# A change to a kernel

A Trainium2 kernel in Tile. Each change is traced through the code before it is run; then its result is given, and at the end why.

## The inputs

From the reference program:

~~~python
D_MODEL = 1024
BATCH = 1
SEQ = 512
DEPTH = 1
CHUNK = 64
D_POOL = D_MODEL // 2
POOL_WINDOWS = (2, 4, 8, 16)
POOL_GROUPS = len(POOL_WINDOWS)
POOL_GROUP_DIM = D_POOL // POOL_GROUPS
D_CONV = D_MODEL // 2
CONV_WIDTH = 3
D_IN = D_POOL + 3 * D_CONV + 2 * D_MODEL
N_KEYS = 128
N_EXPERTS = N_KEYS * N_KEYS
PEER_HEADS = 8
PEER_QUERY_DIM = 256
PEER_HALF = PEER_QUERY_DIM // 2
PEER_TOPK = 16
PEER_TOKEN_BLOCK = 128
RMS_EPS = 1e-6
kernel_name = "hybrid_pool_shortconv_peer_block"
_drawn_inputs = setup_inputs
def setup_inputs(seed: int = 0) -> dict:
    key = jax.random.key(seed)
    ks = jax.random.split(key, 16)
    f32 = jnp.float32
    nrm = lambda k, shape, s: jax.random.normal(k, shape, f32) * s
    L = DEPTH
    return {
        "x": nrm(ks[0], (BATCH, SEQ, D_MODEL), 1.0),
        "g_mix": 1.0 + nrm(ks[1], (L, D_MODEL), 0.02),
        "w_in": nrm(ks[2], (L, D_MODEL, D_IN), D_MODEL ** -0.5),
        "pool_group_w": nrm(ks[3], (L, POOL_GROUPS, POOL_GROUP_DIM, POOL_GROUP_DIM), POOL_GROUP_DIM ** -0.5),
        "pool_scale": 1.0 + nrm(ks[4], (L, D_POOL), 0.02),
        "conv_w": nrm(ks[5], (L, CONV_WIDTH, D_CONV), CONV_WIDTH ** -0.5),
        "w_branch_pool": nrm(ks[6], (L, D_POOL, D_MODEL), D_POOL ** -0.5),
        "w_branch_conv": nrm(ks[7], (L, D_CONV, D_MODEL), D_CONV ** -0.5),
        "w_out": nrm(ks[8], (L, D_MODEL, D_MODEL), D_MODEL ** -0.5),
        "g_ffn": 1.0 + nrm(ks[9], (L, D_MODEL), 0.02),
        "w_q": nrm(ks[10], (L, D_MODEL, PEER_HEADS * PEER_QUERY_DIM), D_MODEL ** -0.5),
        "sub_keys": nrm(ks[11], (L, PEER_HEADS, 2, N_KEYS, PEER_HALF), PEER_HALF ** -0.5),
        "expert_u": nrm(ks[12], (L, N_EXPERTS, D_MODEL), D_MODEL ** -0.5),
        "expert_v": nrm(ks[13], (L, N_EXPERTS, D_MODEL), PEER_HEADS ** -0.5),
        "g_final": 1.0 + nrm(ks[14], (D_MODEL,), 0.02),
    }
def setup_inputs(seed=0):
    import zlib
    import numpy as np
    out = dict(_drawn_inputs(seed))
    spreads = {}
    factors = {'pool_scale': 10.495, 'g_final': 23.853, 'g_ffn': 12.719}
    for name, (base, spread) in spreads.items():
        noise = np.random.default_rng([zlib.crc32(name.encode()), seed]).standard_normal(out[name].shape)
        drawn = base * np.exp(spread * noise) if base else spread * noise
        out[name] = __import__('jax').numpy.asarray(drawn.astype(out[name].dtype))
    for name, factor in factors.items():
        out[name] = (out[name] * factor).astype(out[name].dtype)
    return out
~~~

## The kernel

This version passes the check below.

~~~python
from contextlib import ExitStack
import concourse.bass as bass
import concourse.tile as tile
from concourse import mybir
from concourse._compat import with_exitstack
from concourse.masks import make_identity
F32 = mybir.dt.float32
F32R = mybir.dt.float32r
I32 = mybir.dt.int32
U32 = mybir.dt.uint32
AF = mybir.ActivationFunctionType
ALU = mybir.AluOpType
AX = mybir.AxisListType
P = 128
D = 1024
T = 512
NT = T // P
DC = D // P
H = 8
TOPK = 16
NK = 128
NC = 80
EPS = 1e-6
LOW = -3.0e38
KD = 3
TD = KD * P
U_NORM, U_HEAD, U_GATE, U_BUILD, U_END = 2, 1, 7, 6, 4
TG, IG = 32, 4
def f(ap):
    return ap.bitcast(F32)
@with_exitstack
def block_kernel(ctx: ExitStack, tc: tile.TileContext, io, out, dbg=None):
    nc = tc.nc
    dbg = dbg or {}
    def split(Hd, Ld, src, pool=False):
        nc.scalar.copy(Hd, src)
        (nc.gpsimd if pool else nc.vector).tensor_tensor(Ld, src, f(Hd), ALU.subtract)
    def mm3(o, lh, ll, rh, rl, first, last):
        nc.tensor.matmul(o, lh, rh, start=first, stop=False)
        nc.tensor.matmul(o, lh, rl, start=False, stop=False)
        nc.tensor.matmul(o, ll, rh, start=False, stop=last)
    psum = ctx.enter_context(tc.tile_pool(name="psum", bufs=1, space=bass.MemoryType.PSUM))
    def bank(i, dt=F32):
        return psum.tile([P, 512], dt, tag=f"b{i}", name=f"b{i}")
    ring = [0]
    def rbank(lo=0, hi=8):
        ring[0] += 1
        return bank(lo + ring[0] % (hi - lo))
    keep = ctx.enter_context(tc.tile_pool(name="keep", bufs=1))
    work = ctx.enter_context(tc.tile_pool(name="work", bufs=2))
    x1 = keep.tile([P, NT, D], F32, name="x1")
    for tb in range(NT):
        nc.sync.dma_start(x1[:, tb], io["x"][tb * P:(tb + 1) * P])
    gb = work.tile([P, D], F32, tag="gb", name="gb", bufs=1)
    nc.scalar.dma_start(gb, io["g_mix"][None, :].to_broadcast([P, D]))
    pscale = keep.tile([P, 4], F32, name="pscale")
    nc.scalar.dma_start(pscale, io["pool_scale"])
    cw = keep.tile([P, 12], F32, name="cw")
    nc.scalar.dma_start(cw, io["conv_w"])
    ident = keep.tile([P, P], F32, name="ident")
    make_identity(nc, ident)
    iota = keep.tile([P, P], F32, name="iota")
    nc.gpsimd.iota(iota, pattern=[[1, P]], base=0, channel_multiplier=0, allow_small_or_imprecise_dtypes=True)
    rcnt = keep.tile([P, 4, 16], F32, name="rcnt")
    for g, w in enumerate((2, 4, 8, 16)):
        nc.vector.tensor_scalar(rcnt[:, g], iota[:, :16], 1.0, float(w), op0=ALU.add, op1=ALU.min)
    nc.vector.reciprocal(rcnt, rcnt)
    rank0 = keep.tile([P, TOPK], F32, name="rank0")
    nc.vector.tensor_scalar(rank0, iota[:, :TOPK], 2.0, 1.0, op0=ALU.mult, op1=ALU.max)
    ones = keep.tile([P, NT * TOPK], U32, name="ones")
    nc.vector.memset(ones, 1)
    thirty = keep.tile([P, NT * TOPK], U32, name="thirty")
    nc.vector.memset(thirty, 30)
    def rms(x_tb, junk):
        st = work.tile([P, 4], F32, tag="rms", name="st", bufs=4)
        nc.scalar.activation(junk, x_tb, AF.Square, accum_out=st[:, 0:1])
        nc.vector.tensor_scalar(st[:, 1:2], st[:, 0:1], 1.0 / D, EPS, op0=ALU.mult, op1=ALU.add)
        nc.scalar.activation(st[:, 2:3], st[:, 1:2], AF.Sqrt)
        nc.vector.reciprocal(st[:, 2:3], st[:, 2:3])
        nc.vector.tensor_tensor(st[:, 3:4], st[:, 2:3], st[:, 2:3], ALU.mult)
        nc.vector.tensor_tensor(st[:, 3:4], st[:, 3:4], st[:, 1:2], ALU.mult)
        nc.vector.tensor_scalar(st[:, 3:4], st[:, 3:4], -0.5, 1.5, op0=ALU.mult, op1=ALU.add)
        nc.vector.tensor_tensor(st[:, 3:4], st[:, 3:4], st[:, 2:3], ALU.mult)
        return st[:, 3:4]
    def norm(tb, g, dst=None):
        xg = dst if dst is not None else work.tile([P, D], F32, tag="xg", name="xg", bufs=2)
        r = rms(x1[:, tb], xg)
        nc.vector.scalar_tensor_tensor(xg, x1[:, tb], r, g, op0=ALU.mult, op1=ALU.mult)
        return xg
    def norm_T(tb, xg, hH, hL, banks):
        ts = slice(tb * P, (tb + 1) * P)
        for q in range(2):
            b = banks[q] if banks else rbank()
            for c in range(4):
                nc.tensor.transpose(b[:, c * P:(c + 1) * P], xg[:, (4 * q + c) * P:(4 * q + c + 1) * P], ident)
            split(hH[:, 4 * q:4 * q + 4, ts], hL[:, 4 * q:4 * q + 4, ts], b.rearrange("p (c t) -> p c t", c=4))
    wpool = tc.alloc_tile_pool(name="wpool", bufs=2, side="right", reuse_waits="tile")
    fpool = tc.alloc_tile_pool(name="fpool", bufs=1, reuse_waits="tile")
    nw = [0]
    def load_w(src, n, m):
        raw = wpool.tile([P, n, m], F32, tag="raw", name="raw")
        wh = wpool.tile([P, n, m], F32R, tag="wh", name="wh")
        wl = wpool.tile([P, n, m], F32R, tag="wl", name="wl")
        nc.sync.dma_start(raw, src)
        nw[0] += 1
        split(wh, wl, raw, pool=nw[0] % 2 == 0)
        return wh, wl
    hH = keep.tile([P, DC, T], F32R, tag="hH", name="hH")
    hL = keep.tile([P, DC, T], F32R, tag="hL", name="hL")
    for tb in range(NT):
        norm_T(tb, norm(tb, gb), hH, hL, None)
    w_in = io["w_in"].rearrange("(k p) m -> p k m", p=P)
    def z_pair(col):
        return load_w(w_in[:, :, col:col + 256], DC, 256)
    def z_chunk(w, u):
        o = rbank()
        for k in range(DC):
            mm3(o, w[0][:, k, u * P:(u + 1) * P], w[1][:, k, u * P:(u + 1) * P], hH[:, k], hL[:, k], k == 0, k == DC - 1)
        return o
    pHL = fpool.tile([P, 2, 4, T], F32R, name="pHL")
    pH, pL = pHL[:, 0], pHL[:, 1]
    yH = fpool.tile([P, 4, T], F32R, name="yH")
    yL = fpool.tile([P, 4, T], F32R, name="yL")
    mH = fpool.tile([P, DC, T], F32R, name="mH")
    mL = fpool.tile([P, DC, T], F32R, name="mL")
    gw = wpool.tile([P, 4, P], F32, tag="raw", name="gw")
    nc.sync.dma_start(gw, io["pool_group_w"].rearrange("g c d -> c g d"))
    gwH = fpool.tile([P, 4, P], F32R, tag="sg", name="gwH", bufs=4)
    gwL = fpool.tile([P, 4, P], F32R, tag="sg", name="gwL", bufs=4)
    split(gwH, gwL, gw)
    for g, w in enumerate((2, 4, 8, 16)):
        if g % 2 == 0:
            wz = z_pair(g * P)
        z = z_chunk(wz, g % 2)
        u = fpool.tile([P, T], F32, tag="u", name="u", bufs=2)
        nc.scalar.copy(u, z)
        s = u
        step = 1
        while step < w:
            s2 = fpool.tile([P, T], F32, tag="s", name="s2", bufs=2)
            nc.vector.tensor_copy(s2[:, :step], s[:, :step])
            nc.vector.tensor_tensor(s2[:, step:], s[:, step:], s[:, :T - step], ALU.add)
            s, step = s2, step * 2
        p = fpool.tile([P, T], F32, tag="p", name="p", bufs=2)
        nc.vector.tensor_tensor(p[:, :16], s[:, :16], rcnt[:, g], ALU.mult)
        nc.vector.tensor_tensor(p[:, :16], p[:, :16], u[:, :16], ALU.subtract)
        nc.vector.scalar_tensor_tensor(p[:, 16:], s[:, 16:], 1.0 / w, u[:, 16:], op0=ALU.mult, op1=ALU.subtract)
        qH = fpool.tile([P, T], F32R, tag="sg", name="qH", bufs=4)
        qL = fpool.tile([P, T], F32R, tag="sg", name="qL", bufs=4)
        split(qH, qL, p)
        o = rbank()
        mm3(o, gwH[:, g], gwL[:, g], qH, qL, True, True)
        nc.scalar.activation(pH[:, g], o, AF.Copy, scale=pscale[:, g:g + 1])
        nc.vector.scalar_tensor_tensor(pL[:, g], o, pscale[:, g:g + 1], f(pH[:, g]), op0=ALU.mult, op1=ALU.subtract)
    for hf in range(2):
        wc = z_pair(512 + hf * 256)
        wv = z_pair(1536 + hf * 256)
        us = []
        for e in range(2):
            zc = z_chunk(wc, e)
            cs = fpool.tile([P, T], F32, tag="u", name="cs", bufs=2)
            nc.scalar.copy(cs, zc)
            us.append(cs)
        for e in range(2):
            zv = z_chunk(wv, e)
            up = fpool.tile([P, T + 2], F32, tag="up", name="up", bufs=2)
            nc.vector.memset(up[:, 0:2], 0.0)
            nc.vector.tensor_tensor(up[:, 2:], zv, us[e], ALU.mult)
            g = hf * 2 + e
            y = fpool.tile([P, T], F32, tag="s", name="y", bufs=2)
            nc.vector.tensor_scalar(y, up[:, 0:T], cw[:, g:g + 1], None, op0=ALU.mult)
            for k in (1, 2):
                nc.vector.scalar_tensor_tensor(y, up[:, k:k + T], cw[:, 4 * k + g:4 * k + g + 1], y, op0=ALU.mult, op1=ALU.add)
            us[e] = y
        wb = z_pair(1024 + hf * 256)
        for e in range(2):
            zb = z_chunk(wb, e)
            p = fpool.tile([P, T], F32, tag="p", name="yb", bufs=2)
            nc.vector.tensor_tensor(p, zb, us[e], ALU.mult)
            split(yH[:, hf * 2 + e], yL[:, hf * 2 + e], p)
    w_bp = io["w_branch_pool"].rearrange("(k p) m -> p k m", p=P)
    w_bc = io["w_branch_conv"].rearrange("(k p) m -> p k m", p=P)
    def branch(w, aH, aL, u):
        o = rbank()
        for k in range(4):
            mm3(o, w[0][:, k, u * P:(u + 1) * P], w[1][:, k, u * P:(u + 1) * P], aH[:, k], aL[:, k], k == 0, k == 3)
        return o
    for hf in range(4):
        sg = []
        for gate in range(2):
            w = z_pair(2048 + 1024 * gate + hf * 256)
            for e in range(2):
                z = z_chunk(w, e)
                s = fpool.tile([P, T], F32, tag="sg", name="sg", bufs=4)
                nc.scalar.activation(s, z, AF.Sigmoid)
                sg.append(s)
        wp_ = load_w(w_bp[:, :, hf * 256:(hf + 1) * 256], 4, 256)
        wc_ = load_w(w_bc[:, :, hf * 256:(hf + 1) * 256], 4, 256)
        for e in range(2):
            j = hf * 2 + e
            oa = branch(wp_, pH, pL, e)
            ob = branch(wc_, yH, yL, e)
            m = fpool.tile([P, T], F32, tag="p", name="m", bufs=2)
            t = fpool.tile([P, T], F32, tag="s", name="t", bufs=2)
            nc.vector.tensor_tensor(m, oa, sg[e], ALU.mult)
            nc.vector.tensor_tensor(t, ob, sg[2 + e], ALU.mult)
            nc.vector.tensor_tensor(m, m, t, ALU.add)
            split(mH[:, j], mL[:, j], m)
    w_o = io["w_out"].rearrange("(k p) m -> p k m", p=P)
    gb2 = work.tile([P, D], F32, tag="gb", name="gb2", bufs=1)
    nc.sync.dma_start(gb2, io["g_ffn"][None, :].to_broadcast([P, D]))
    hn = keep.tile([P, NT - KD, D], F32, name="hn")
    h2H = keep.tile([P, DC, T], F32R, tag="hH", name="h2H")
    h2L = keep.tile([P, DC, T], F32R, tag="hL", name="h2L")
    def w_out_block(wo, tb, cols):
        o = rbank()
        ts = slice(tb * P, (tb + 1) * P)
        for k in range(DC):
            w = wo[k // 4]
            mm3(o, mH[:, k, ts], mL[:, k, ts], w[0][:, k % 4], w[1][:, k % 4], k == 0, k == DC - 1)
        nc.vector.tensor_tensor(x1[:, tb, cols], o, x1[:, tb, cols], ALU.add)
    def load_wo(hf):
        cols = slice(hf * 512, (hf + 1) * 512)
        return [load_w(w_o[:, 4 * q:4 * q + 4, cols], 4, 512) for q in range(2)], cols
    wo, cols = load_wo(0)
    for tb in range(NT):
        w_out_block(wo, tb, cols)
    wo, cols = load_wo(1)
    xgs = []
    for tb in range(NT):
        w_out_block(wo, tb, cols)
        if tb >= 1:
            norm_T(tb - 1, xgs[tb - 1], h2H, h2L, None)
        xgs.append(norm(tb, gb2, hn[:, tb - KD] if tb >= KD else None))
    if "x1" in dbg:
        nc.sync.dma_start(dbg["x1"].rearrange("(n p) d -> p n d", p=P), x1)
    fpool.release()
    upool = tc.alloc_tile_pool(name="upool", bufs=2, reuse_waits="tile")
    qpool = tc.alloc_tile_pool(name="qpool", bufs=1, reuse_waits="tile")
    n_ahead = U_NORM + H * U_HEAD + U_GATE + (TD // 4 - 1) // U_BUILD + 1 + U_END
    dram = ctx.enter_context(tc.tile_pool(name="dram", bufs=1, space=bass.MemoryType.DRAM))
    Gd = dram.tile([TD // TG, P, NK, TG], F32, name="Gd")
    Ad = dram.tile([n_ahead, P, TD], F32, name="Ad")
    raws, us, hid = {}, {}, {}
    nu = [0]
    def u_load(i):
        if i < NK:
            raws[i] = upool.tile([P, DC, P], F32, tag="ur", name="ur", bufs=3)
            nc.sync.dma_start(raws[i], io["expert_ut"][i])
    def u_high(i):
        if i < NK:
            us[i] = [upool.tile([P, DC, P], F32R, tag=f"u{x}", name=f"u{x}", bufs=3) for x in "HL"]
            nc.scalar.copy(us[i][0], raws[i])
    def u_low(i, eng):
        if i < NK:
            eng.tensor_tensor(us[i][1], raws.pop(i), f(us[i][0]), ALU.subtract)
    def u_split(i, eng):
        u_high(i)
        u_low(i, eng)
    def u_mm(i):
        o = bank(i % 2)
        uH, uL = us.pop(i)
        for c in range(DC):
            mm3(o[:, :TD], uH[:, c], uL[:, c], h2H[:, c, :TD], h2L[:, c, :TD], c == 0, c == DC - 1)
        return o
    def u_act(i, o):
        a = upool.tile([P, TD], F32, tag="a", name="a", bufs=3)
        nc.scalar.activation(a, o[:, :TD], AF.Gelu)
        if i < n_ahead:
            nc.scalar.dma_start(Ad[i], a)
        else:
            hid[i] = a
    def u_tick(n=1, eng=nc.gpsimd):
        for _ in range(n):
            i = nu[0]
            nu[0] += 1
            u_load(i + 3)
            u_high(i + 2)
            if eng is not None:
                u_low(i + 2, eng)
            u_act(i, u_mm(i))
    ms = tc.manual_schedule()
    ms.__enter__()
    for i in range(3):
        u_load(i)
    for i in range(2):
        u_split(i, nc.vector)
    skT = qpool.tile([P, 2 * H, NK], F32, name="skT")
    nc.sync.dma_start(skT, io["sub_keys_t"])
    w_q = io["w_q"].rearrange("(k p) m -> p k m", p=P)
    tv = qpool.tile([P, NT, 2 * H, TOPK], F32, name="tv")
    ti = qpool.tile([P, NT, 2 * H, TOPK], U32, name="ti")
    fv = qpool.tile([P, NT, H, TOPK], F32, name="fv")
    fp = qpool.tile([P, NT, H, TOPK], U32, name="fp")
    key = [qpool.tile([P, NT, H, TOPK], F32, name=f"key{s}") for s in range(2)]
    def top16(vals, idx, src, scratch):
        lo, hi = slice(0, 8), slice(8, 16)
        for tb in order:
            nc.vector.max(vals[:, tb, lo], src[:, tb])
        for tb in order:
            nc.vector.max_index(idx[:, tb, lo], vals[:, tb, lo], src[:, tb])
        for tb in order:
            nc.vector.match_replace(scratch[:, tb], vals[:, tb, lo], src[:, tb], LOW)
        for tb in order:
            nc.vector.max(vals[:, tb, hi], scratch[:, tb])
        for tb in order:
            nc.vector.max_index(idx[:, tb, hi], vals[:, tb, hi], scratch[:, tb])
    order = [NT - 1 - i for i in range(NT)]
    cands = {}
    def load_q(h):
        raw = wpool.tile([P, DC, 256], F32, tag="raw", name="raw")
        wh = wpool.tile([P, DC, 256], F32R, tag="wh", name="wh")
        wl = wpool.tile([P, DC, 256], F32R, tag="wl", name="wl")
        nc.sync.dma_start(raw, w_q[:, :, h * 256:(h + 1) * 256])
        split(wh, wl, raw, pool=True)
        return wh, wl
    def queries(w, s):
        o = bank(2 + s)
        for k in range(DC):
            mm3(o, w[0][:, k, s * P:(s + 1) * P], w[1][:, k, s * P:(s + 1) * P], h2H[:, k], h2L[:, k], k == 0, k == DC - 1)
        q = qpool.tile([P, T], F32, tag="q", name="q", bufs=2)
        nc.scalar.copy(q, o)
        return q
    def best_keys(q, h, s):
        n = 2 * h + s
        o = bank(4 + s)
        for tb in range(NT):
            nc.tensor.matmul(o[:, tb * P:(tb + 1) * P], q[:, tb * P:(tb + 1) * P], skT[:, n], start=True, stop=True)
        sc = qpool.tile([P, NT, NK], F32, tag="sc", name="sc", bufs=2)
        nc.scalar.copy(sc, o.rearrange("p (n k) -> p n k", n=NT))
        sc2 = qpool.tile([P, NT, NK], F32, tag="sc2", name="sc2", bufs=1)
        top16(tv[:, :, n], ti[:, :, n], sc, sc2)
    def candidates(h):
        cand = qpool.tile([P, NT, NC], F32, tag="cand", name="cand", bufs=1)
        c0, a0, na, nb = 0, 0, 2, 16
        while a0 < TOPK:
            dst = cand[:, :, c0:c0 + na * nb].rearrange("p n (a b) -> p n a b", a=na)
            nc.gpsimd.tensor_tensor(dst, tv[:, :, 2 * h, a0:a0 + na][:, :, :, None].to_broadcast([P, NT, na, nb]),
                                    tv[:, :, 2 * h + 1, None, :nb].to_broadcast([P, NT, na, nb]), ALU.add)
            c0, a0 = c0 + na * nb, a0 + na
            na, nb = a0, nb // 2
        cands[h] = cand
    eqs = {}
    def best_pairs(h):
        cand = cands.pop(h)
        c2 = qpool.tile([P, NT, NC], F32, tag="c2", name="c2", bufs=1)
        top16(fv[:, :, h], fp[:, :, h], cand, c2)
        dk = [qpool.tile([P, NT, TOPK], U32, tag=f"dk{k}", name=f"dk{k}", bufs=1) for k in range(5)]
        t_, m_, q_, x_, b_ = dk
        p_ = fp[:, :, h]
        cst = lambda c: c.rearrange("p (n k) -> p n k", n=NT)
        af = qpool.tile([P, NT, TOPK], F32, tag="af", name="af", bufs=1)
        nc.vector.tensor_scalar(t_, p_, 4, None, op0=ALU.logical_shift_right)
        nc.vector.tensor_scalar(q_, p_, 15, None, op0=ALU.bitwise_and)
        nc.vector.tensor_scalar(m_, t_, 1, None, op0=ALU.max)
        nc.vector.tensor_tensor(b_, cst(thirty), m_, ALU.logical_shift_right)
        nc.vector.tensor_tensor(b_, q_, b_, ALU.bitwise_and)
        nc.vector.tensor_scalar(m_, m_, -1, 5, op0=ALU.mult, op1=ALU.add)
        nc.vector.tensor_tensor(x_, q_, m_, ALU.logical_shift_right)
        nc.vector.tensor_tensor(t_, cst(ones), t_, ALU.logical_shift_left)
        nc.vector.scalar_tensor_tensor(af, x_, 2.0, t_, op0=ALU.mult, op1=ALU.add)
        full = [P, NT, TOPK, TOPK]
        for s, (r, tab) in enumerate(((af, rank0), (b_, iota))):
            eq = qpool.tile(full, F32, tag=f"eq{s}", name="eq", bufs=1)
            nc.vector.tensor_tensor(eq, r[:, :, :, None].to_broadcast(full),
                                    tab[:, None, None, :TOPK].to_broadcast(full), ALU.is_equal)
            tf = qpool.tile([P, NT, TOPK], F32, tag="tf", name="tf", bufs=2)
            nc.vector.tensor_copy(tf, ti[:, :, 2 * h + s])
            eqs[h, s] = (eq, tf)
    def pair_mults(h):
        full = [P, NT, TOPK, TOPK]
        for s in range(2):
            eq, tf = eqs[h, s]
            nc.gpsimd.tensor_tensor(eq, eq, tf[:, :, None, :].to_broadcast(full), ALU.mult)
    def pair_keys(h):
        for s in range(2):
            nc.vector.tensor_reduce(key[s][:, :, h], eqs.pop((h, s))[0], AX.X, ALU.add)
    w = load_q(0)
    u_tick(U_NORM)
    norm_T(NT - 1, xgs[NT - 1], h2H, h2L, (bank(6), bank(7)))
    for h in range(H):
        q0 = queries(w, 0)
        if h > 0:
            best_keys(q1, h - 1, 1)
            candidates(h - 1)
        w_next = load_q(h + 1) if h + 1 < H else None
        q1 = queries(w, 1)
        best_keys(q0, h, 0)
        if h > 1:
            pair_keys(h - 2)
        if h > 0:
            best_pairs(h - 1)
        u_tick(U_HEAD)
        if h > 0:
            pair_mults(h - 1)
        w = w_next
    best_keys(q1, H - 1, 1)
    u_tick()
    candidates(H - 1)
    u_tick()
    pair_keys(H - 2)
    best_pairs(H - 1)
    u_tick(2)
    pair_mults(H - 1)
    u_tick(U_GATE - 4)
    gate = qpool.tile([P, NT, H, TOPK], F32, tag="sc2", name="gate", bufs=1)
    zs = qpool.tile([P, NT, H], F32, tag="dk0", name="zs", bufs=1)
    nc.vector.tensor_tensor(gate, fv, fv[:, :, :, 0:1].to_broadcast([P, NT, H, TOPK]), ALU.subtract)
    nc.scalar.activation(gate, gate, AF.Exp)
    nc.vector.tensor_reduce(zs, gate, AX.X, ALU.add)
    nc.vector.reciprocal(zs, zs)
    nc.vector.tensor_tensor(gate, gate, zs[:, :, :, None].to_broadcast([P, NT, H, TOPK]), ALU.mult)
    pair_keys(H - 1)
    cols = [upool.tile([P, KD, P], F32, name=f"col{s}", bufs=1) for s in range(3)]
    for s, src in enumerate((key[0], key[1], gate)):
        b = bank(2 + s)
        for tb in range(KD):
            nc.tensor.transpose(b[:, tb * P:(tb + 1) * P], src[:, tb].rearrange("p h k -> p (h k)"), ident)
        nc.scalar.copy(cols[s].rearrange("p n t -> p (n t)"), b[:, :TD])
    gidx = upool.tile([P, NT - KD, P], I32, name="gidx", bufs=1)
    ggate = upool.tile([P, NT - KD, P], F32, name="ggate", bufs=1)
    for tb in range(KD, NT):
        nc.vector.scalar_tensor_tensor(gidx[:, tb - KD], key[0][:, tb].rearrange("p h k -> p (h k)"), float(NK),
                                       key[1][:, tb].rearrange("p h k -> p (h k)"), op0=ALU.mult, op1=ALU.add)
        nc.vector.tensor_copy(ggate[:, tb - KD], gate[:, tb].rearrange("p h k -> p (h k)"))
    if "gate" in dbg:
        for nm, tl in (("gate", gate), ("key0", key[0]), ("key1", key[1])):
            nc.sync.dma_start(dbg[nm].rearrange("(n p) d -> p n d", p=P), tl.rearrange("p n h k -> p n (h k)"))
    wpool.release()
    qpool.release()
    opool = tc.alloc_tile_pool(name="opool", bufs=4, reuse_waits="tile")
    spool = tc.alloc_tile_pool(name="spool", bufs=3, side="right", reuse_waits="tile")
    for n in range(TD // 4):
        tb, t0 = divmod(4 * n, P)
        if n % U_BUILD == 0:
            u_tick(1, None)
        if 4 * n % TG == 0:
            stage = spool.tile([P, NK, TG], F32, tag="stage", name="stage")
        if n % U_BUILD == U_BUILD - 2:
            u_low(nu[0] + 1, nc.vector)
        b = bank(2 + n % 6)
        oi = opool.tile([P, 4, P], F32, tag="oi", name="oi")
        full = [P, 4, P]
        nc.vector.tensor_tensor(oi, iota[:, None, :].to_broadcast(full),
                                cols[0][:, tb, t0:t0 + 4][:, :, None].to_broadcast(full), ALU.is_equal)
        oj = opool.tile([P, 4, P], F32, tag="oj", name="oj")
        nc.vector.tensor_tensor(oj, iota[:, None, :].to_broadcast(full),
                                cols[1][:, tb, t0:t0 + 4][:, :, None].to_broadcast(full), ALU.is_equal)
        nc.gpsimd.tensor_tensor(oj, oj, cols[2][:, tb, t0:t0 + 4][:, :, None].to_broadcast(full), ALU.mult)
        for t in range(4):
            nc.tensor.matmul(b[:, t * P:(t + 1) * P], oj[:, t], oi[:, t], start=True, stop=True)
        t1 = 4 * n % TG
        nc.scalar.copy(stage[:, :, t1:t1 + 4], b.rearrange("p (t i) -> p i t", t=4))
        if t1 + 4 == TG:
            nc.sync.dma_start(Gd[4 * n // TG], stage)
    opool.release()
    spool.release()
    vpool = tc.alloc_tile_pool(name="vpool", bufs=2, reuse_waits="tile")
    vraw, vs, gts, ws, abs_ = {}, {}, {}, {}, {}
    def v_load(i):
        if i < NK:
            vraw[i] = vpool.tile([P, D], F32, tag="vr", name="vr", bufs=3)
            nc.sync.dma_start(vraw[i], io["expert_v"][i * P:(i + 1) * P])
    def g_load(i):
        if i < NK:
            if i % IG == 0:
                gt = vpool.tile([P, TD // TG, IG, TG], F32, tag="gt", name="gt")
                nc.sync.dma_start(gt.rearrange("p n i t -> p n (i t)"),
                                  Gd[:, :, i:i + IG, :].rearrange("n j i t -> j n (i t)"))
                for k in range(IG):
                    gts[i + k] = gt[:, :, k]
            if i < n_ahead:
                abs_[i] = vpool.tile([P, TD], F32, tag="ab", name="ab", bufs=3)
                nc.sync.dma_start(abs_[i], Ad[i])
    def v_split(i, pool):
        if i < NK:
            vH = vpool.tile([P, D], F32R, tag="vH", name="vH", bufs=3)
            vL = vpool.tile([P, D], F32R, tag="vL", name="vL", bufs=3)
            split(vH, vL, vraw.pop(i), pool=pool)
            vs[i] = (vH, vL)
    def weigh(i):
        if i < NK:
            a = abs_.pop(i) if i < n_ahead else hid.pop(i)
            nc.vector.tensor_tensor(a.rearrange("p (n t) -> p n t", t=TG), a.rearrange("p (n t) -> p n t", t=TG), gts.pop(i), ALU.mult)
            wH = vpool.tile([P, TD], F32R, tag="wH", name="wH")
            wL = vpool.tile([P, TD], F32R, tag="wL", name="wL")
            split(wH, wL, a)
            ws[i] = (wH, wL)
    def v_mm(i):
        wH, wL = ws.pop(i)
        vH, vL = vs.pop(i)
        for tb in range(KD):
            ts = slice(tb * P, (tb + 1) * P)
            for lw, rw, last in ((wH, vH, False), (wH, vL, False), (wL, vH, True)):
                for hf in range(2):
                    nc.tensor.matmul(acc[tb][hf], lw[:, ts], rw[:, hf * 512:(hf + 1) * 512],
                                     start=i == 0 and rw is vH and lw is wH, stop=last and i == NK - 1)
    dots = upool.tile([P, NT - KD, P], F32, name="dots", bufs=1)
    CH, LAG, GB = 16, 4, 6
    plan = []
    for g in range(NT - KD):
        for c in range(P // CH + 1):
            if c < P // CH:
                plan += [("u", g, k) for k in range(c * CH, (c + 1) * CH)]
            if c:
                plan += [("v", g, k) for k in range((c - 1) * CH, c * CH)]
    rows = {}
    n_issue, n_done = [0], [0]
    def gather_issue(upto):
        while n_issue[0] < min(upto, len(plan)):
            kind, g, k = plan[n_issue[0]]
            r = vpool.tile([P, D], F32, tag="gr", name="gr", bufs=GB)
            nc.gpsimd.indirect_dma_start(out=r, out_offset=None, in_=io["expert_u" if kind == "u" else "expert_v"],
                                         in_offset=bass.IndirectOffsetOnAxis(ap=gidx[:, g, k:k + 1], axis=0))
            rows[n_issue[0]] = r
            n_issue[0] += 1
    def gather_use(upto):
        while n_done[0] < min(upto, len(plan)):
            n = n_done[0]
            kind, g, k = plan[n]
            r = rows.pop(n)
            if kind == "u":
                nc.vector.tensor_tensor_reduce(out=r, in0=r, in1=hn[:, g], op0=ALU.mult, op1=ALU.add, scale=1.0,
                                               scalar=0.0, accum_out=dots[:, g, k:k + 1])
                if k % CH == CH - 1:
                    cs = slice(k - CH + 1, k + 1)
                    nc.scalar.activation(dots[:, g, cs], dots[:, g, cs], AF.Gelu)
                    nc.gpsimd.tensor_tensor(dots[:, g, cs], dots[:, g, cs], ggate[:, g, cs], ALU.mult)
            else:
                nc.vector.scalar_tensor_tensor(x1[:, KD + g], r, dots[:, g, k:k + 1], x1[:, KD + g], op0=ALU.mult, op1=ALU.add)
            n_done[0] += 1
    gfin = vpool.tile([P, D], F32, name="gfin", bufs=1)
    def finish(tb):
        yo = vpool.tile([P, D], F32, tag="gr", name="yo", bufs=GB)
        r = rms(x1[:, tb], yo)
        nc.vector.scalar_tensor_tensor(yo, x1[:, tb], r, gfin, op0=ALU.mult, op1=ALU.mult)
        nc.sync.dma_start(out[tb * P:(tb + 1) * P], yo)
    acc = [[bank(2 + 2 * tb + hf) for hf in range(2)] for tb in range(KD)]
    for i in range(3):
        v_load(i)
    for i in range(2):
        v_split(i, True)
    gather_issue(LAG)
    g_load(0)
    g_load(1)
    u_tick(U_END)
    assert nu[0] == n_ahead
    weigh(0)
    nc.sync.dma_start(gfin, io["g_final"][None, :].to_broadcast([P, D]))
    units = n_ahead * 0.25 + (NK - n_ahead) - 4
    spent = 0.0
    for i in range(NK):
        v_load(i + 3)
        g_load(i + 2)
        both = i + 1 >= n_ahead and i + 1 < NK
        spent += 1 if both else 0.25
        want = int(len(plan) * spent / units)
        v_split(i + 2, both or i % 2 == 0)
        if both:
            u_load(i + 4)
            u_split(i + 3, nc.vector)
            o = u_mm(i + 1)
            u_act(i + 1, o)
        v_mm(i)
        weigh(i + 1)
        gather_use(want)
        gather_issue(want + LAG)
    gather_use(len(plan))
    for tb in range(KD, NT):
        finish(tb)
    for tb in range(KD):
        for hf in range(2):
            nc.vector.tensor_tensor(x1[:, tb, hf * 512:(hf + 1) * 512], acc[tb][hf], x1[:, tb, hf * 512:(hf + 1) * 512], ALU.add)
        finish(tb)
    ms.__exit__(None, None, None)
    vpool.release()
    upool.release()
_SHAPES = {
    "x": (T, D), "g_mix": (D,), "w_in": (D, 4096), "pool_group_w": (4, P, P), "pool_scale": (P, 4), "conv_w": (P, 12),
    "w_branch_pool": (512, D), "w_branch_conv": (512, D), "w_out": (D, D), "g_ffn": (D,), "w_q": (D, 2048),
    "sub_keys_t": (P, 2 * H, NK), "expert_u": (NK * NK, D), "expert_ut": (NK, P, DC, P), "expert_v": (NK * NK, D),
    "g_final": (D,),
}
def _layout(inputs):
    import numpy as _np
    a = {n: _np.asarray(v) for n, v in inputs.items()}
    a["pool_scale"] = a["pool_scale"].reshape(4, P).T
    a["conv_w"] = a["conv_w"].reshape(12, P).T
    a["sub_keys_t"] = a.pop("sub_keys").reshape(2 * H, NK, P).transpose(2, 0, 1)
    a["expert_ut"] = a["expert_u"].reshape(NK, P, DC, P).transpose(0, 3, 2, 1)
    return {n: _np.ascontiguousarray(a[n]).reshape(s) for n, s in _SHAPES.items()}
def kernel(**inputs):
    import concourse.bacc as _bacc
    from concourse.bass_utils import run_bass_kernel_spmd as _run
    nc = _bacc.Bacc("TRN2", target_bir_lowering=False, num_devices=1)
    arrays, io = {}, {}
    for name, a in _layout(inputs).items():
        arrays[f"in_{name}"] = a
        io[name] = nc.dram_tensor(f"in_{name}", a.shape, F32, kind="ExternalInput").ap()
    out = nc.dram_tensor("out_dram", (T, D), F32, kind="ExternalOutput").ap()
    with tile.TileContext(nc) as tc:
        block_kernel(tc, io, out)
    r = _run(nc, [arrays], core_ids=[0])
    return r.results[0]["out_dram"].reshape(1, T, D)
~~~

## The check

Each version is built for the chip and then run in the instruction-level simulator with its race detector on. The run must end, and the outputs must be finite and agree with the reference within bounds. A version can fail by a data race, a semaphore race, a deadlock, NaN or inf, wrong values, a read of memory that it has not written, or a refusal by the build. The simulator fills memory that was never written with NaN and refuses most reads of bytes that still belong to an earlier tile. Tile gives a tile its slot at its first write; tiles of one tag take their slots in the order in which the code first writes them, while other ready work may be reordered; a deadlock over slots is found when the kernel is built.

## Change 1, to the kernel above

~~~diff
--- before.py
+++ after.py
@@ -24,7 +24,7 @@
 LOW = -3.0e38
 KD = 3
 TD = KD * P
-U_NORM, U_HEAD, U_GATE, U_BUILD, U_END = 2, 1, 7, 6, 4
+U_NORM, U_HEAD, U_GATE, U_BUILD, U_END = 2, (1, 1, 2, 1, 2, 1, 2, 1), 6, 6, 4
 TG, IG = 32, 4
 def f(ap):
     return ap.bitcast(F32)
@@ -48,10 +48,12 @@
         return bank(lo + ring[0] % (hi - lo))
     keep = ctx.enter_context(tc.tile_pool(name="keep", bufs=1))
     work = ctx.enter_context(tc.tile_pool(name="work", bufs=2))
+    wpool = tc.alloc_tile_pool(name="wpool", bufs=2, side="right", reuse_waits="tile")
+    fpool = tc.alloc_tile_pool(name="fpool", bufs=1, reuse_waits="tile")
     x1 = keep.tile([P, NT, D], F32, name="x1")
     for tb in range(NT):
         nc.sync.dma_start(x1[:, tb], io["x"][tb * P:(tb + 1) * P])
-    gb = work.tile([P, D], F32, tag="gb", name="gb", bufs=1)
+    gb = fpool.tile([P, D], F32, tag="gb", name="gb")
     nc.scalar.dma_start(gb, io["g_mix"][None, :].to_broadcast([P, D]))
     pscale = keep.tile([P, 4], F32, name="pscale")
     nc.scalar.dma_start(pscale, io["pool_scale"])
@@ -83,7 +85,7 @@
         nc.vector.tensor_tensor(st[:, 3:4], st[:, 3:4], st[:, 2:3], ALU.mult)
         return st[:, 3:4]
     def norm(tb, g, dst=None):
-        xg = dst if dst is not None else work.tile([P, D], F32, tag="xg", name="xg", bufs=2)
+        xg = dst if dst is not None else fpool.tile([P, D], F32, tag="xg", name="xg", bufs=2)
         r = rms(x1[:, tb], xg)
         nc.vector.scalar_tensor_tensor(xg, x1[:, tb], r, g, op0=ALU.mult, op1=ALU.mult)
         return xg
@@ -94,8 +96,6 @@
             for c in range(4):
                 nc.tensor.transpose(b[:, c * P:(c + 1) * P], xg[:, (4 * q + c) * P:(4 * q + c + 1) * P], ident)
             split(hH[:, 4 * q:4 * q + 4, ts], hL[:, 4 * q:4 * q + 4, ts], b.rearrange("p (c t) -> p c t", c=4))
-    wpool = tc.alloc_tile_pool(name="wpool", bufs=2, side="right", reuse_waits="tile")
-    fpool = tc.alloc_tile_pool(name="fpool", bufs=1, reuse_waits="tile")
     nw = [0]
     def load_w(src, n, m):
         raw = wpool.tile([P, n, m], F32, tag="raw", name="raw")
@@ -207,7 +207,7 @@
             nc.vector.tensor_tensor(m, m, t, ALU.add)
             split(mH[:, j], mL[:, j], m)
     w_o = io["w_out"].rearrange("(k p) m -> p k m", p=P)
-    gb2 = work.tile([P, D], F32, tag="gb", name="gb2", bufs=1)
+    gb2 = fpool.tile([P, D], F32, tag="gb", name="gb2")
     nc.sync.dma_start(gb2, io["g_ffn"][None, :].to_broadcast([P, D]))
     hn = keep.tile([P, NT - KD, D], F32, name="hn")
     h2H = keep.tile([P, DC, T], F32R, tag="hH", name="h2H")
@@ -237,7 +237,7 @@
     fpool.release()
     upool = tc.alloc_tile_pool(name="upool", bufs=2, reuse_waits="tile")
     qpool = tc.alloc_tile_pool(name="qpool", bufs=1, reuse_waits="tile")
-    n_ahead = U_NORM + H * U_HEAD + U_GATE + (TD // 4 - 1) // U_BUILD + 1 + U_END
+    n_ahead = U_NORM + sum(U_HEAD) + U_GATE + (TD // 4 - 1) // U_BUILD + 1 + U_END
     dram = ctx.enter_context(tc.tile_pool(name="dram", bufs=1, space=bass.MemoryType.DRAM))
     Gd = dram.tile([TD // TG, P, NK, TG], F32, name="Gd")
     Ad = dram.tile([n_ahead, P, TD], F32, name="Ad")
@@ -361,7 +361,7 @@
         nc.vector.scalar_tensor_tensor(af, x_, 2.0, t_, op0=ALU.mult, op1=ALU.add)
         full = [P, NT, TOPK, TOPK]
         for s, (r, tab) in enumerate(((af, rank0), (b_, iota))):
-            eq = qpool.tile(full, F32, tag=f"eq{s}", name="eq", bufs=1)
+            eq = qpool.tile(full, F32, tag=f"eq{s}", name="eq", bufs=2)
             nc.vector.tensor_tensor(eq, r[:, :, :, None].to_broadcast(full),
                                     tab[:, None, None, :TOPK].to_broadcast(full), ALU.is_equal)
             tf = qpool.tile([P, NT, TOPK], F32, tag="tf", name="tf", bufs=2)
@@ -390,27 +390,28 @@
             pair_keys(h - 2)
         if h > 0:
             best_pairs(h - 1)
-        u_tick(U_HEAD)
-        if h > 0:
+        u_tick(U_HEAD[h])
+        if 0 < h < H - 1:
             pair_mults(h - 1)
         w = w_next
     best_keys(q1, H - 1, 1)
-    u_tick()
+    u_tick(2)
+    pair_mults(H - 2)
     candidates(H - 1)
     u_tick()
-    pair_keys(H - 2)
     best_pairs(H - 1)
-    u_tick(2)
-    pair_mults(H - 1)
-    u_tick(U_GATE - 4)
     gate = qpool.tile([P, NT, H, TOPK], F32, tag="sc2", name="gate", bufs=1)
     zs = qpool.tile([P, NT, H], F32, tag="dk0", name="zs", bufs=1)
     nc.vector.tensor_tensor(gate, fv, fv[:, :, :, 0:1].to_broadcast([P, NT, H, TOPK]), ALU.subtract)
+    pair_keys(H - 2)
+    pair_mults(H - 1)
+    u_tick()
     nc.scalar.activation(gate, gate, AF.Exp)
     nc.vector.tensor_reduce(zs, gate, AX.X, ALU.add)
     nc.vector.reciprocal(zs, zs)
     nc.vector.tensor_tensor(gate, gate, zs[:, :, :, None].to_broadcast([P, NT, H, TOPK]), ALU.mult)
     pair_keys(H - 1)
+    u_tick(U_GATE - 4)
     cols = [upool.tile([P, KD, P], F32, name=f"col{s}", bufs=1) for s in range(3)]
     for s, src in enumerate((key[0], key[1], gate)):
         b = bank(2 + s)
@@ -428,8 +429,20 @@
             nc.sync.dma_start(dbg[nm].rearrange("(n p) d -> p n d", p=P), tl.rearrange("p n h k -> p n (h k)"))
     wpool.release()
     qpool.release()
+    vpool = tc.alloc_tile_pool(name="vpool", bufs=3, reuse_waits="tile")
     opool = tc.alloc_tile_pool(name="opool", bufs=4, reuse_waits="tile")
     spool = tc.alloc_tile_pool(name="spool", bufs=3, side="right", reuse_waits="tile")
+    vraw, vs, gts, ws, abs_ = {}, {}, {}, {}, {}
+    def v_load(i):
+        if i < NK:
+            vraw[i] = vpool.tile([P, D], F32, tag="vr", name="vr", bufs=3)
+            nc.sync.dma_start(vraw[i], io["expert_v"][i * P:(i + 1) * P])
+    def v_split(i, pool):
+        if i < NK:
+            vH = vpool.tile([P, D], F32R, tag="vH", name="vH", bufs=3)
+            vL = vpool.tile([P, D], F32R, tag="vL", name="vL", bufs=3)
+            split(vH, vL, vraw.pop(i), pool=pool)
+            vs[i] = (vH, vL)
     for n in range(TD // 4):
         tb, t0 = divmod(4 * n, P)
         if n % U_BUILD == 0:
@@ -438,6 +451,10 @@
             stage = spool.tile([P, NK, TG], F32, tag="stage", name="stage")
         if n % U_BUILD == U_BUILD - 2:
             u_low(nu[0] + 1, nc.vector)
+        if TD // 4 - 12 <= n < TD // 4 - 9:
+            v_load(n - (TD // 4 - 12))
+        if n in (TD // 4 - 6, TD // 4 - 3):
+            v_split((n - (TD // 4 - 6)) // 3, True)
         b = bank(2 + n % 6)
         oi = opool.tile([P, 4, P], F32, tag="oi", name="oi")
         full = [P, 4, P]
@@ -452,38 +469,27 @@
         t1 = 4 * n % TG
         nc.scalar.copy(stage[:, :, t1:t1 + 4], b.rearrange("p (t i) -> p i t", t=4))
         if t1 + 4 == TG:
-            nc.sync.dma_start(Gd[4 * n // TG], stage)
+            nc.scalar.dma_start(Gd[4 * n // TG], stage)
     opool.release()
     spool.release()
-    vpool = tc.alloc_tile_pool(name="vpool", bufs=2, reuse_waits="tile")
-    vraw, vs, gts, ws, abs_ = {}, {}, {}, {}, {}
-    def v_load(i):
-        if i < NK:
-            vraw[i] = vpool.tile([P, D], F32, tag="vr", name="vr", bufs=3)
-            nc.sync.dma_start(vraw[i], io["expert_v"][i * P:(i + 1) * P])
+    epool = tc.alloc_tile_pool(name="epool", bufs=2, reuse_waits="tile")
     def g_load(i):
         if i < NK:
             if i % IG == 0:
-                gt = vpool.tile([P, TD // TG, IG, TG], F32, tag="gt", name="gt")
+                gt = epool.tile([P, TD // TG, IG, TG], F32, tag="gt", name="gt")
                 nc.sync.dma_start(gt.rearrange("p n i t -> p n (i t)"),
                                   Gd[:, :, i:i + IG, :].rearrange("n j i t -> j n (i t)"))
                 for k in range(IG):
                     gts[i + k] = gt[:, :, k]
             if i < n_ahead:
-                abs_[i] = vpool.tile([P, TD], F32, tag="ab", name="ab", bufs=3)
+                abs_[i] = epool.tile([P, TD], F32, tag="ab", name="ab", bufs=3)
                 nc.sync.dma_start(abs_[i], Ad[i])
-    def v_split(i, pool):
-        if i < NK:
-            vH = vpool.tile([P, D], F32R, tag="vH", name="vH", bufs=3)
-            vL = vpool.tile([P, D], F32R, tag="vL", name="vL", bufs=3)
-            split(vH, vL, vraw.pop(i), pool=pool)
-            vs[i] = (vH, vL)
     def weigh(i):
         if i < NK:
             a = abs_.pop(i) if i < n_ahead else hid.pop(i)
             nc.vector.tensor_tensor(a.rearrange("p (n t) -> p n t", t=TG), a.rearrange("p (n t) -> p n t", t=TG), gts.pop(i), ALU.mult)
-            wH = vpool.tile([P, TD], F32R, tag="wH", name="wH")
-            wL = vpool.tile([P, TD], F32R, tag="wL", name="wL")
+            wH = epool.tile([P, TD], F32R, tag="wH", name="wH")
+            wL = epool.tile([P, TD], F32R, tag="wL", name="wL")
             split(wH, wL, a)
             ws[i] = (wH, wL)
     def v_mm(i):
@@ -509,7 +515,7 @@
     def gather_issue(upto):
         while n_issue[0] < min(upto, len(plan)):
             kind, g, k = plan[n_issue[0]]
-            r = vpool.tile([P, D], F32, tag="gr", name="gr", bufs=GB)
+            r = epool.tile([P, D], F32, tag="gr", name="gr", bufs=GB)
             nc.gpsimd.indirect_dma_start(out=r, out_offset=None, in_=io["expert_u" if kind == "u" else "expert_v"],
                                          in_offset=bass.IndirectOffsetOnAxis(ap=gidx[:, g, k:k + 1], axis=0))
             rows[n_issue[0]] = r
@@ -529,21 +535,17 @@
             else:
                 nc.vector.scalar_tensor_tensor(x1[:, KD + g], r, dots[:, g, k:k + 1], x1[:, KD + g], op0=ALU.mult, op1=ALU.add)
             n_done[0] += 1
-    gfin = vpool.tile([P, D], F32, name="gfin", bufs=1)
+    gfin = epool.tile([P, D], F32, name="gfin", bufs=1)
     def finish(tb):
-        yo = vpool.tile([P, D], F32, tag="gr", name="yo", bufs=GB)
+        yo = epool.tile([P, D], F32, tag="gr", name="yo", bufs=GB)
         r = rms(x1[:, tb], yo)
         nc.vector.scalar_tensor_tensor(yo, x1[:, tb], r, gfin, op0=ALU.mult, op1=ALU.mult)
         nc.sync.dma_start(out[tb * P:(tb + 1) * P], yo)
     acc = [[bank(2 + 2 * tb + hf) for hf in range(2)] for tb in range(KD)]
-    for i in range(3):
-        v_load(i)
-    for i in range(2):
-        v_split(i, True)
     gather_issue(LAG)
     g_load(0)
     g_load(1)
-    u_tick(U_END)
+    u_tick(U_END, nc.vector)
     assert nu[0] == n_ahead
     weigh(0)
     nc.sync.dma_start(gfin, io["g_final"][None, :].to_broadcast([P, D]))
@@ -573,6 +575,7 @@
             nc.vector.tensor_tensor(x1[:, tb, hf * 512:(hf + 1) * 512], acc[tb][hf], x1[:, tb, hf * 512:(hf + 1) * 512], ALU.add)
         finish(tb)
     ms.__exit__(None, None, None)
+    epool.release()
     vpool.release()
     upool.release()
 _SHAPES = {
~~~

### Trace

1. The diff, hunk by hunk.
 - `U_HEAD` becomes a tuple of eight and `U_GATE` becomes 6. This touches tick counts, `n_ahead`, and the `Ad` shape.
 - `wpool` and `fpool` are allocated earlier. `gb`, `xg` and `gb2` move from `work` to `fpool`.
 - `n_ahead` uses `sum(U_HEAD)`.
 - `eq0` and `eq1` get `bufs=2`.
 - The head loop and its tail reorder `pair_mults(H - 2)`, `pair_keys(H - 2)`, `pair_mults(H - 1)`, the ticks and the gate subtraction.
 - `vpool` opens before `opool`; `v_load` and `v_split` move up and are called inside the build loop.
 - The `Gd` store goes to the scalar queue.
 - A new `epool` holds `gt`, `ab`, `wH`, `wL`, `gr`, `gfin`.
 - The prologue loads and splits of `v` go away, `u_tick(U_END, nc.vector)` replaces the default, and `epool.release()` is added.

2. Tick count. The sum of `U_HEAD` is 1+1+2+1+2+1+2+1 = 11. The build runs (96-1)//6+1 = 16 ticks, so `n_ahead` = 2+11+6+16+4 = 39. Traced: `u_tick(U_NORM)` gives 2, the heads 11, the tail `u_tick(2)`, `u_tick()`, `u_tick()`, `u_tick(U_GATE - 4)` gives 2+1+1+2 = 6, the build 16 (n = 0, 6, ..., 90), the end 4. That is 39, so `assert nu[0] == n_ahead` holds. `U_HEAD` has no other reader than `U_HEAD[h]` and the sum.

3. Handover to the main loop. Tick 38 loads raw 41, splits 40 and multiplies 38. `both` is first true at i = 38: `u_load(42)`, `u_split(41)`, `u_mm(39)`. Raw 41 is loaded and 39 and 40 are split, so the indices join. The three `uH` slots hold 39, 40, 41 after 38 was popped. `ur` 42 takes the slot of 39, split long before. At i < 39 `weigh` takes `abs_`, and from 39 `hid`, filled in the same iteration by `u_act(i + 1, o)`.

4. Gather pacing. `units` = 9.75+89-4 = 94.75; `spent` ends at 89+39*0.25 = 98.75, so `want` passes 256 before the end. One full unit adds 256/94.75 = 2.7, at most 3 rows, and LAG is 4, so each used row was issued earlier. At most 4 of 6 `gr` slots are held. Closed.

5. Does anything in `fpool` outlive its release? `xgs[0..2]` are `xg` tiles, read by `norm_T(tb - 1, ...)` at tb = 1, 2, 3, all ahead of `fpool.release()`. The late `norm_T(NT - 1, xgs[NT - 1], ...)` reads `xgs[3]`, which is `hn[:, 0]` from `keep`, since tb = 3 >= KD. `gb2` is last read by `norm(3, ...)`, before the release. `gb2` takes the single `gb` slot, whose reads ended in the first norm loop. The two `xg` slots: `norm(2)` needs that of `xgs[0]`, read by `norm_T(0)` at tb = 1. No late reader is left.

6. `upool` then lies over `gb` and `xg`: `ur` is 3*4096 = 12288 bytes and those tags are 4096+8192. Could `u_load(0)` wait for something behind it? The first three `ur` loads between them wait for `norm(3)` and the transposes of `xgs[2]`, which are earlier in the code and need only loads that are earlier too. No cycle.

7. Space per partition. `keep`: 16384+32768+4096 plus about 1952 small = 55200; `work` about 128.
 - Phase one: `wpool` 6*8192 = 49152, `fpool` 90176+12288 = 102464. Total 206944, the same bytes as with `work` holding them.
 - Query phase: `upool` 12288+24576+4608+4608+1536 = 47616. `qpool` is 24576 for skT, tv, ti, fv, fp and the keys; 10240 for q, sc, sc2; 3840 for cand, c2, dk; 256 af; 16384 for four `eq` tiles; 512 tf. That is 55808. Total 55200+128+49152+47616+55808 = 207904. The SBUF page of the Trainium skill gives about 208 KiB usable, leaving about 5,000. The old layout had 8192 less in `eq` and 12288 more in `work`, so it stood at 212000.
 - Build: `vpool` 9*4096 = 36864, `opool` 16384, `spool` 49152. Total 55328+47616+102400 = 205344.
 - Last phase: `epool` 12288+4608+6144+24576+4096 = 51712. Total 191520. Everything fits.

8. Pool order. The left stack is `upool`, `qpool`; then `upool`, `vpool`, `opool`; `opool` is released from the top and `epool` takes its place; the end releases `epool`, `vpool`, `upool`. `vr`, `vH` and `vL` appear before `opool.release()`, so `vpool` does not grow under `epool`. Tags added to a pool below a newer one also occur with `hH` in `keep`. The stack is orderly.

9. `eq` and `tf` in the tail. At h = 7: `pair_keys(5)`, `best_pairs(6)`, and no `pair_mults`, since `0 < h < H - 1` fails. After the loop: `pair_mults(6)`, `candidates(7)`, `best_pairs(7)`, `pair_keys(6)`, `pair_mults(7)`, `pair_keys(7)`. When `best_pairs(7)` writes `eq`, head 6 still holds one slot per tag: two are live, and two exist. `tf` has two slots for two tiles a head; those of head 6 are last read by `pair_mults(6)`, ahead of `best_pairs(7)`. With `pair_mults(6)` after it, this would have been a slot deadlock; it is not so placed. Each head gets equality, multiply, reduce once, in that order, and `key` is complete for 0..7 before the transposes.

10. Other tail tiles. `cand` of head 7 takes the slot last read by `best_pairs(6)`. `gate` takes `sc2`, last read in `best_keys(q1, H - 1, 1)`; `zs` takes `dk0`, last read inside `best_pairs(7)`. The subtraction reads `fv` after `best_pairs(7)` filled head 7. All in time.

11. Early `v` work. n = 84, 85, 86 load 0, 1, 2; n = 90 and 93 split 0 and 1. Main i = 0 loads 3 into the slot of raw 0 and splits 2 into the third `vH` slot; `v_mm(0)` finds 0 in `vs`. A middle trip, i = 50, loads 53, splits 52, multiplies 50, and holds three pairs at most. The last trips are guarded by `i < NK`. `vpool` lies on the bytes of `qpool`, whose last reads (`cols`, `gidx`, `ggate`) come before its release, with waits per tile. The subtraction on gpsimd touches SBUF only.

12. `nc.scalar.dma_start(Gd[4 * n // TG], stage)`. Is the copy just issued on ACT finished when the DMA reads? Queue order alone does not say so; the dependence is through the `stage` tile, which gets a wait, as with `a` and `Ad[i]`. `g_load` reads `Gd`, a pool tile in DRAM, from sync: the read of all 12 blocks depends on all 12 stores. The DMA page of the Trainium skill says only the completion semaphore orders such a pair, and the tracked tile supplies it.

13. `epool` overlies `opool`, a tail of `qpool`, and part of the right side used by `spool` and `wpool`. A `gr` or `gt` write can come soon after the last `stage` store; its slot waits for those tiles, all issued earlier. `u_tick(U_END, nc.vector)` only moves a subtraction of SBUF operands to VectorE, as `u_split(i, nc.vector)` does. `acc` takes banks 2 to 7 at `v_mm(0)`, after the last build copy; ticks stay on banks 0 and 1.

14. Weighing. No fault remains. The riskiest new access is the write of `eq` and `tf` by `best_pairs(H - 1)` with head 6 unreduced, closed by `bufs=2` and by `pair_mults(H - 2)` standing before it. The remaining doubt is the reuse of released bytes across `vpool`, `opool` and `epool`. The forecast is a pass.

Verdict before the run: it passes the check (chance of passing: 88 in 100).

### Result

The version passed the check.

## Why change 1 passed

A near version deadlocked:

~~~text
DeadlockException: Deadlock detected!
Tile ur_3941 (needed by I-3942, InstDMACopy from kernel.py::249) is waiting for a slot of tag 'ur' (without tag= or offset=, a tile's tag is its name) of pool 'upool' (bufs=3); all of that tag's slots are held by ur_3782, ur_3867, ur_3907.
Tile eq_3852 (needed by I-3853, InstTensorTensor from kernel.py::365) is waiting for a slot of tag 'eq0' of pool 'qpool' (bufs=1); all of that tag's slots are held by eq_3637.
If the tiles on a line above must be live at the same time, raise bufs= for their tag or give some of them another tag.
  line 604, in kernel: with tile.TileContext(nc) as tc:
~~~

From that version to this one:

~~~diff
--- before.py
+++ after.py
@@ -362,5 +362,5 @@
         full = [P, NT, TOPK, TOPK]
         for s, (r, tab) in enumerate(((af, rank0), (b_, iota))):
-            eq = qpool.tile(full, F32, tag=f"eq{s}", name="eq", bufs=1)
+            eq = qpool.tile(full, F32, tag=f"eq{s}", name="eq", bufs=2)
             nc.vector.tensor_tensor(eq, r[:, :, :, None].to_broadcast(full),
                                     tab[:, None, None, :TOPK].to_broadcast(full), ALU.is_equal)
~~~

The place most likely to break is the tail of the head loop. At h = 7 the guard `if 0 < h < H - 1:` skips `pair_mults`, and head 6's `eq` tiles, written in `best_pairs(6)`, stay live. After the loop the code runs `pair_mults(H - 2)`, `candidates(H - 1)`, `best_pairs(H - 1)`, and only then `pair_keys(H - 2)`, the last reader of head 6's tiles. `best_pairs(H - 1)` therefore writes a second `eq0` and a second `eq1` while the first are held. `bufs=2` gives each tag two slots.

The near version differs only in `bufs=1`. Its message says `eq_3852` waits for tag `eq0`, whose one slot `eq_3637` holds. The message does not name heads, but the code does: for every earlier head `pair_keys(h - 2)` stands before `best_pairs(h - 1)`, so these are heads 7 and 6. The releasing read stands behind the blocked write in VectorE's scheduled order, so the slot never frees. The `ur` line is likely a consequence: later ticks cannot proceed.

The rule, from the message and the code: tiles of one tag live at once need that many slots. In the earlier kernel `pair_keys(H - 2)` stood before `best_pairs(H - 1)`, so one slot was enough.

The trace in hindsight. Step 9 decided it: two heads live, two slots. Its `tf` count also holds: two slots, head 6's last read in `pair_mults(6)`.

Step 7 recounts correctly: 207904 - 8192 + 12288 is 212000, and the 12288 in `work` were one `gb` (4096) and two `xg` (8192).

No step on which the verdict rests is false. Step 9's aside that `pair_mults(6)` after `best_pairs(7)` would have been a slot deadlock over `tf` was not run and is not supported: those reads are on `nc.gpsimd`, not behind the blocked write on VectorE. Step 12's wait on `stage` and step 13's reuse under `epool` rested on the builder's tracking; the simulator pass settles them for the check, not for the chip.

To carry over. When a change moves the last reader of a single-slot tile behind the next write of the same tag, count the tiles live at that write and compare with `bufs`.
